# A change to a kernel

A Trainium2 kernel in raw Bass. Each change is traced through the code before it is run; then its result is given, and at the end why.

## The inputs

From the reference program:

~~~python
D_MODEL = 1024
BATCH = 1
SEQ = 256
DEPTH = 2
LRU_WIDTH = 512
LRU_BLOCKS = 8
LRU_BLOCK = LRU_WIDTH // LRU_BLOCKS
LRU_C = 8.0
CONV_WIDTH = 4
RWKV_HEADS = 8
RWKV_HEAD = 64
RWKV_WIDTH = RWKV_HEADS * RWKV_HEAD
W_LORA = 64
A_LORA = 64
G_LORA = 128
LN_X_EPS = 1e-5 * RWKV_HEAD
MLSTM_HEADS = 8
MLSTM_HEAD = 128
MLSTM_WIDTH = MLSTM_HEADS * MLSTM_HEAD
MLSTM_CHUNK = 128
D_FF = 2816
N_EXPERTS = 8
TOP_K = 2
EXPERT_BLOCK = 256
RMS_EPS = 1e-6
EVEN_IN = 2 * LRU_WIDTH + 3 * RWKV_WIDTH + W_LORA + A_LORA + G_LORA
ODD_IN = 2 * MLSTM_WIDTH + 2 * MLSTM_HEADS
kernel_name = 'hybrid_rglru_rwkv7_mlstm_moe'
~~~

The reference program's inputs, by name, type and shape:

~~~text
x: float32 [1, 256, 1024]
l0_norm_mix: float32 [1024]
l0_w_in: float32 [1024, 2816]
l0_conv_w: float32 [4, 512]
l0_conv_b: float32 [512]
l0_gate_a_w: float32 [8, 64, 64]
l0_gate_a_b: float32 [512]
l0_gate_x_w: float32 [8, 64, 64]
l0_gate_x_b: float32 [512]
l0_lru_lambda: float32 [512]
l0_shift_mu: float32 [1792]
l0_w0: float32 [512]
l0_w_up: float32 [64, 512]
l0_a0: float32 [512]
l0_a_up: float32 [64, 512]
l0_g_up: float32 [128, 512]
l0_k_k: float32 [512]
l0_k_a: float32 [512]
l0_r_k: float32 [8, 64]
l0_ln_x_w: float32 [512]
l0_ln_x_b: float32 [512]
l0_w_out: float32 [1024, 1024]
l0_norm_ffn: float32 [1024]
l0_ffn_w1: float32 [1024, 2816]
l0_ffn_w3: float32 [1024, 2816]
l0_ffn_w2: float32 [2816, 1024]
l1_norm_mix: float32 [1024]
l1_w_in: float32 [1024, 2064]
l1_conv_w: float32 [4, 1024]
l1_conv_b: float32 [1024]
l1_wq: float32 [8, 128, 128]
l1_wk: float32 [8, 128, 128]
l1_wv: float32 [8, 128, 128]
l1_ig_b: float32 [8]
l1_fg_b: float32 [8]
l1_mh_norm_w: float32 [1024]
l1_w_out: float32 [1024, 1024]
l1_norm_ffn: float32 [1024]
l1_router: float32 [1024, 8]
l1_moe_w1: float32 [8, 1024, 2816]
l1_moe_w3: float32 [8, 1024, 2816]
l1_moe_w2: float32 [8, 2816, 1024]
final_norm: float32 [1024]
~~~

## The kernel

This version passes the check below. Parts that the changes do not touch are left out, as marked.

~~~python
from contextlib import ExitStack
import numpy as np
import concourse.bass as bass
from concourse import mybir
ALU = mybir.AluOpType
ACT = mybir.ActivationFunctionType
AX = mybir.AxisListType
F32 = mybir.dt.float32
I32 = mybir.dt.int32
U32 = mybir.dt.uint32
U8 = mybir.dt.uint8
P = 128
T = 256
D = 1024
KD = D // P
CH = T // P
F = 2816
NF = F // P
RS = NF // 2
GROUPS = [(0, 4), (4, 8), (8, 11)]
E = 8
HD = 64
LV = 7
# ... lines 24 to 29 stand in the diff
                  ("l0_gate_x_b", 4), ("l0_lru_lambda", 4), ("l0_shift_mu", 14), ("l0_w0", 4),
                  ("l0_a0", 4), ("l0_k_k", 4), ("l0_k_a", 4), ("l0_r_k", 4), ("l0_ln_x_w", 4),
                  ("l0_ln_x_b", 4), ("l0_norm_ffn", 8), ("l1_norm_mix", 8), ("l1_conv_w", 32),
                  ("l1_conv_b", 8), ("l1_mh_norm_w", 8), ("l1_norm_ffn", 8), ("final_norm", 8)]:
    VECS[_name] = NV
    NV += _n
IDENT, BLK, ONES, MEAN_D, MEAN_H, BLKM, SU, IU, SL, IOTA, ROWS, EPS = [P * i for i in range(12)]
# ... lines 37 to 61 left out
def hybrid_rglru_rwkv7_mlstm_moe(nc, A, out):
    ctx = ExitStack()
    with ctx:
        def sb(name, shape, dt=F32):
            return ctx.enter_context(nc.sbuf_tensor(name, shape, dt))
        def sem(name):
            return ctx.enter_context(nc.semaphore(name))
        REG = RS * D
        W = sb("W", [P, 3 * REG])
        RA, RB, RC = 0, REG, 2 * REG
        x = sb("x", [P, KD, T])
        xn = sb("xn", [P, KD, T])
        SN = 12900
        S = sb("S", [P, SN])
# ... lines 76 to 80 left out
        ps = ctx.enter_context(nc.psum_tensor("ps", [P, 8, 512], F32))
        def view(buf, start, pattern, /, **dims):
            n = 1
            for v in dims.values():
                n *= v
            return buf[:, start:start + n].rearrange(pattern, **dims)
        def col(name, j):
            return vec[:, VECS[name] + j:VECS[name] + j + 1]
        def con(at, rows=slice(0, P), n=P):
            return cf[rows, at:at + n]
        WIN_BLOCKS = [(20, 2), (12, 4), (8, 4), (16, 4), (0, 4), (4, 4)]
        win = []
        at = RA
# ... lines 94 to 102 left out
        at = 0
        def take(n):
            nonlocal at
            at += n
            assert at <= SN
            return at - n
# ... lines 109 to 151 left out
        w1r = view(W, RA, "p (k n) -> p k n", k=KD, n=RS * P)
        w3r = view(W, RB, "p (k n) -> p k n", k=KD, n=RS * P)
        w2r = view(W, RC, "p (s n) -> p s n", s=RS, n=D)
# ... lines 155 to 166 left out
        at = 0
# ... lines 168 to 173 left out
        enm = view(S, take(512), "p (b t) -> p b t", b=2, t=T)
        CN = view(S, take(512), "p (b t) -> p b t", b=2, t=T)
        kw = view(S, take(256), "p (b t) -> p b t", b=2, t=P)
        qsc = view(S, take(256), "p (b t) -> p b t", b=2, t=P)
        den = view(S, take(512), "p (b t) -> p b t", b=2, t=T)
        wts = S[:, take(8):][:, 0:8]
        gtok = view(S, take(16), "p (c h) -> p c h", c=CH, h=8)
        at0 = take(10 * T)
# ... lines 182 to 207 stand in the diff
        sq_done, mean_done, root_done, xn_done = sem("sq_done"), sem("mean_done"), sem("root_done"), sem("xn_done")
        zeroed = sem("zeroed")
        proj, part, mixed, lgact = sem("proj"), sem("part"), sem("mixed"), sem("lgact")
        omm_done, lora_act, kk_sq, kk_sum, kk_root, kk_ready = [sem(n) for n in
            ("omm_done", "lora_act", "kk_sq", "kk_sum", "kk_root", "kk_ready")]
        z_done, sg_done, am_done, a_done, g_done, g_out, cum_done, e_done = [sem(n) for n in
            ("z_done", "sg_done", "am_done", "a_done", "g_done", "g_out", "cum_done", "e_done")]
        lam_exp, lam_in, sp4_done = sem("lam_exp"), sem("lam_in"), sem("sp4_done")
        conv0, lgate, lgate_out, lth, lth_in, lroot, y_lru = [sem(n) for n in
            ("conv0", "lgate", "lgate_out", "lth", "lth_in", "lroot", "y_lru")]
        ops_done, tr_done, tr_out, pair_done, pair_out, xt_init = [sem(n) for n in
            ("ops_done", "tr_done", "tr_out", "pair_done", "pair_out", "xt_init")]
        zmm, zcp, xmm, xcp = sem("zmm"), sem("zcp"), sem("xmm"), sem("xcp")
        nv_done, nv_out, u_done, u_out, st_done, st_out, y_done, y_out = [sem(n) for n in
            ("nv_done", "nv_out", "u_done", "u_out", "st_done", "st_out", "y_done", "y_out")]
        ln_mm, ln_c, ln_sq, ln_root, bonus_mm, y_rw = [sem(n) for n in
            ("ln_mm", "ln_c", "ln_sq", "ln_root", "bonus_mm", "y_rw")]
        wo_done, res_done = sem("wo_done"), sem("res_done")
        up_done, silu_done, hid_done, down_done = [sem(n) for n in ("up_done", "silu_done", "hid_done", "down_done")]
        gt_done, p1, rows_in, row_g, row_m, rows_done, gtr_done, gtok_out = [sem(n) for n in
            ("gt_done", "p1", "rows_in", "row_g", "row_m", "rows_done", "gtr_done", "gtok_out")]
        xm_out, z_out, conv1, xc_done, qkv_done, qk_out, kv_out = [sem(n) for n in
            ("xm_out", "z_out", "conv1", "xc_done", "qkv_done", "qk_out", "kv_out")]
        bc_done, kq_done, dlog_done, exp_done, masked, wts_done, enm_out, qsc_done, kw_done = [sem(n) for n in
            ("bc_done", "kq_done", "dlog_done", "exp_done", "masked", "wts_done", "enm_out", "qsc_done", "kw_done")]
        cn_done, cn_out, sT_done, nd_done, h_done, hsq_done, hm_done, hroot_done, y1_done = [sem(n) for n in
# ... lines 234 to 243 stand in the diff
        block = ctx.enter_context(nc.Block())
        PAIRS = []
        for b, (j0, n) in enumerate(WIN_BLOCKS):
            for i in range(0, n, 2):
                PAIRS.append((b, i * P, j0 + i))
# ... lines 249 to 252 left out
        def _(sp):
            sp.dma_start(x[:, :, :], A["xT"].rearrange("(k p) t -> p k t", p=P)).then_inc(in_x, 16)
            sp.dma_start(cf[:, :], A["cf"]).then_inc(in_con, 16)
            w = A["l0_w_in"].rearrange("(k p) n -> p k n", p=P)
            for b, (j0, n) in enumerate(WIN_BLOCKS):
                sp.dma_start(win[b], w[:, :, j0 * P:(j0 + n) * P]).then_inc(in_win[b], 16)
                if b == 1:
                    sp.dma_start(small0, A["small0"]).then_inc(in_small0, 16)
            sp.dma_start(wo0, A["l0_w_out"].rearrange("(k p) n -> p k n", p=P)).then_inc(in_wo0, 16)
            def ring(w1, w3, w2, h, wait13, wait2):
                for g, (s0, s1) in enumerate(GROUPS):
                    c0, c1 = (RS * h + s0) * P, (RS * h + s1) * P
                    wait13(g)
                    sp.dma_start(w1r[:, :, s0 * P:s1 * P], w1[:, :, c0:c1]).then_inc(in_w1[g], 16)
                    sp.dma_start(w3r[:, :, s0 * P:s1 * P], w3[:, :, c0:c1]).then_inc(in_w3[g], 16)
                    wait2(g)
                    sp.dma_start(w2r[:, s0:s1, :], w2[:, RS * h + s0:RS * h + s1, :]).then_inc(in_w2[g], 16)
# ... lines 270 to 272 left out
            sp.wait_ge(y_lru, 1)
            sp.wait_ge(y_rw, 2)
            ring(f1, f3, f2, 0, lambda g: None,
                 lambda g: sp.wait_ge(wo_done, 4) if g == 0 else None)
            ring(f1, f3, f2, 1, lambda g: sp.wait_ge(up_done, GROUPS[g][1]),
                 lambda g: sp.wait_ge(down_done, GROUPS[g][1]))
            w = A["l1_w_in"].rearrange("(k p) n -> p k n", p=P)
            sp.wait_ge(up_done, NF)
            sp.dma_start(wgt, A["wgt"].rearrange("p (k n) -> p k n", k=KD)).then_inc(in_xm, 16)
            sp.dma_start(sel, A["sel"].rearrange("p (h n) -> p h n", h=8)).then_inc(in_xm, 16)
            sp.dma_start(wxm, w[:, :, 0:D]).then_inc(in_xm, 16)
            sp.dma_start(wz, w[:, :, D:2 * D]).then_inc(in_z, 16)
# ... lines 285 to 332 stand in the diff
            sp.wait_ge(stored, 16 * KD)
        @block.gpsimd
        def _(pool):
            n = [0]
# ... lines 337 to 345 left out
            for q in range(4):
                ins = nc.gpsimd.tensor_copy(XT[:, q], con(IDENT).unsqueeze(1).broadcast_to([P, 4, P]))
                ins = nc.gpsimd.tensor_copy(X[:, q], con(IDENT).unsqueeze(1).broadcast_to([P, 4, P]))
                ins.then_inc(xt_init, 1)
            pool.wait_ge(res_done, 16)
            nc.gpsimd.memset(xmp[:, :, 0:3], 0.0).then_inc(zeroed, 1)
            for h in range(8):
                pool.wait_ge(exp_done, h + 1)
# ... lines 354 to 365 stand in the diff
                return nc.tensor.matmul(o, l, r, start=start, stop=stop, **kw)
            def norm_mean(i, bank):
                for k in range(KD):
                    pe.wait_ge(sq_done, KD * i + k + 1)
                    ins = mm(ps[:, bank, 0:T], con(MEAN_D), xn[:, k, :], k == 0, k == KD - 1)
# ... lines 371 to 373 left out
            def project(i):
                b, c0, j = PAIRS[i]
                if c0 == 0:
                    pe.wait_ge(in_win[b], 16)
# ... lines 378 to 392 left out
            pe.wait_ge(in_small0, 16)
# ... lines 394 to 450 left out
            for q in range(4):
# ... lines 452 to 458 left out
                bank, = claim(1)
# ... lines 460 to 478 left out
            for c in range(CH):
                if c == 1:
                    pe.wait_ge(st_out, 1)
                for hh in range(8):
                    q, j = 2 * c + hh % 2, hh // 2
                    bank = 0 if c == 0 or hh % 2 else 1
# ... lines 485 to 541 left out
            def up(f):
                h, s = divmod(f, RS)
                g = min(s // 4, 2)
                if s % 4 == 0:
                    pe.wait_ge(in_w1[g], 16 * (h + 1))
                    pe.wait_ge(in_w3[g], 16 * (h + 1))
                if f >= 4:
                    pe.wait_ge(hid_done, f - 3)
                for a, w in enumerate((w1r, w3r)):
                    for k in range(KD):
                        if f == 0 and a == 0:
                            pe.wait_ge(xn_done, KD + k + 1)
                        ins = mm(ps[:, 4 + f % 4, a * T:(a + 1) * T], w[:, k, s * P:(s + 1) * P], xn[:, k, :],
                                 k == 0, k == KD - 1)
                ins.then_inc(up_done, 1)
            def down(f):
                h, s = divmod(f, RS)
                if s % 4 == 0:
                    pe.wait_ge(in_w2[min(s // 4, 2)], 16 * (h + 1))
                pe.wait_ge(hid_done, f + 1)
                for d in range(KD):
                    ins = mm(ps[:, d // 2, (d % 2) * T:(d % 2 + 1) * T], w2r[:, s, d * P:(d + 1) * P], hid0[:, f % 4, :],
                             f == 0 and d % 2 == 0, f == NF - 1, skip_group_check=True)
                ins.then_inc(down_done, 1)
            up(0)
            up(1)
            pe.wait_ge(res_done, 8)
# ... lines 569 to 580 left out
            pe.wait_ge(res_done, 16)
            for i in range(8):
# ... lines 583 to 590 left out
                ins.then_inc(p1, 1)
# ... lines 592 to 631 left out
            for h in range(8):
# ... lines 633 to 638 left out
                mm(ps[:, b0 + 1, T + P:2 * T], kw[:, s, :], con(ONES), True, True).then_inc(cn_done, 1)
# ... lines 640 to 648 left out
                ins.then_inc(nd_done, 1)
            pe.wait_ge(h_done, 8)
            for i in range(4):
                pe.wait_ge(hsq_done, i + 1)
                mm(ps[:, i, :], con(MEAN_H), xc1[:, 2 * i:2 * i + 2, :].rearrange("p j t -> p (j t)"), True, True).then_inc(hm_done, 1)
            pe.wait_ge(hroot_done, 4)
            pe.wait_ge(in_wo1, 16)
            for i in range(4):
                pe.wait_ge(y1_done, 2 * i + 2)
# ... lines 658 to 666 left out
            for c in range(CH):
                for i in range(2):
                    for k in range(4):
                        ins = nc.tensor.transpose(ps[:, 2 * c + i, k * P:(k + 1) * P], xn[:, 4 * i + k, c * P:(c + 1) * P], con(IDENT))
                    ins.then_inc(tk_done, 1)
            pe.wait_ge(sel_done, 1)
            mm(ps[:, 5, 16:24], con(SU), rt[:, 12, :], True, True)
            mm(ps[:, 5, 24:32], con(ONES), rt[:, 12, :], True, False)
# ... lines 675 to 774 stand in the diff
        def _(act):
            n = [0]
            def step(ins):
                n[0] += 1
# ... lines 779 to 781 left out
            act.dma_start(vec[:, :], A["vecs"]).then_inc(in_con, 16)
            act.dma_start(lmf, A["lm"]).then_inc(in_late, 16)
            act.dma_start(gb[:, :], A["gb"]).then_inc(in_late, 16)
            def norm_squares(ready, each):
                for k in range(KD):
                    ready(k)
                    A_(xn[:, k, :], x[:, k, :], ACT.Square).then_inc(sq_done, 1)
            def norm_root(i, bank):
# ... lines 790 to 793 left out
                A_(rs[:, :], ps[:, bank, 0:T], ACT.Sqrt, bias=con(EPS, n=1)).then_inc(root_done, 1)
# ... lines 795 to 800 left out
            def shifted(i):
                act.wait_ge(proj, i + 1)
                act.wait_ge(omm_done, 1)
                for u in range(2):
                    m = MIXAT[PAIRS[i][2] + u]
                    A_(mix[:, m, :], ps[:, i % 4, u * T:(u + 1) * T], ACT.Copy, scale=OMM[:, m:m + 1]).then_inc(part, 1)
# ... lines 807 to 830 left out
            A_(gate_rw[:, :, :].rearrange("p j t -> p (j t)"), ps[:, 4:6, :].rearrange("p b n -> p (b n)"), ACT.Copy).then_inc(g_out, 1)
# ... lines 832 to 840 left out
            for i in (7, 8):
                act.wait_ge(proj, i + 1)
                for u in range(2):
                    A_(lxp[:, 2 * (i - 7) + u, 3:259], ps[:, i % 4, u * T:(u + 1) * T], ACT.Copy).then_inc(lgact, 1)
# ... lines 845 to 848 left out
            def tr_evac(dst, i):
                act.wait_ge(tr_done, i + 1)
                A_(dst[:, i % 2, :, :].rearrange("p j v -> p (j v)"), ps[:, 4 + i % 4, :], ACT.Copy).then_inc(tr_out, 1)
# ... lines 852 to 867 left out
            for lv in range(1, LV):
                for q in range(4):
                    act.wait_ge(zmm, 4 * (lv - 1) + q + 1)
                    A_(Z[:, q].rearrange("p j t -> p (j t)"), ps[:, q, :], ACT.Copy).then_inc(zcp, 1)
            for c in range(CH):
# ... lines 873 to 875 left out
                if c == 1:
                    pairs = ps[:, 1, :].rearrange("p (j u v) -> p j u v", j=4, u=2)
                    A_(RHS[:, c].rearrange("p (j u) v -> p j u v", u=2)[:, :, 0, :], pairs[:, :, 0, :], ACT.Copy)
                    odd = ps[:, 0, :].rearrange("p (j u v) -> p j u v", j=4, u=2)
                    A_(RHS[:, c].rearrange("p (j u) v -> p j u v", u=2)[:, :, 1, :], odd[:, :, 1, :], ACT.Copy).then_inc(nv_out, 1)
                else:
                    A_(RHS[:, c].rearrange("p h v -> p (h v)"), ps[:, c, :], ACT.Copy).then_inc(nv_out, 1)
                act.wait_ge(u_done, c + 1)
                A_(U[:, c].rearrange("p h v -> p (h v)"), ps[:, 2, :], ACT.Copy).then_inc(u_out, 1)
                act.wait_ge(y_done, c + 1)
                for par in range(2):
                    A_(y0[half(par), :, c, :], ps[half(par), 4 + 2 * par + c, :].rearrange("p (j t) -> p j t", j=4),
                       ACT.Copy).then_inc(y_out, 1)
# ... lines 889 to 891 left out
            A_(y0f[:, :, :].rearrange("p j t -> p (j t)"), ps[:, 4:6, :].rearrange("p b n -> p (b n)"), ACT.Sqrt,
               bias=con(EPS + 1, n=1)).then_inc(ln_root, 1)
            act.wait_ge(wo_done, 4)
            norm_squares(lambda k: act.wait_ge(res_done, k + 1), None)
            norm_root(1, 4)
            for f in range(NF):
# ... lines 898 to 900 left out
                A_(sil0[:, f % 4, :], ps[:, 4 + f % 4, 0:T], ACT.Silu).then_inc(silu_done, 1)
            norm_squares(lambda k: act.wait_ge(res_done, 8 + k + 1), None)
# ... lines 903 to 909 left out
            for i in range(4):
                act.wait_ge(p1, i + 1)
                A_(xmp[:, 2 * i:2 * i + 2, 3:259], ps[:, i, :].rearrange("p (u t) -> p u t", u=2), ACT.Copy).then_inc(xm_out, 1)
            for j in range(8):
                act.wait_ge(conv1, j + 1)
                A_(xc1[:, j, :], xc1[:, j, :], ACT.Silu, bias=col("l1_conv_b", j)).then_inc(xc_done, 1)
            for i in range(4):
                act.wait_ge(p1, i + 5)
                A_(zs[:, 2 * i:2 * i + 2, :], ps[:, i, :].rearrange("p (u t) -> p u t", u=2), ACT.Sigmoid).then_inc(z_out, 1)
            act.wait_ge(gtr_done, 1)
            A_(gtok[:, :, :], ps[:, 5, 0:16].rearrange("p (c h) -> p c h", c=CH), ACT.Copy).then_inc(gtok_out, 1)
# ... lines 921 to 923 left out
            for i in range(4):
# ... lines 925 to 927 left out
                A_(k1[:, 2 * i:2 * i + 2, :], ps[:, b0 + 1, :].rearrange("p (u t) -> p u t", u=2), ACT.Copy).then_inc(qk_out, 1)
            for h in range(8):
# ... lines 930 to 937 left out
                A_(enm[:, s, :], ps[:, b0, T:2 * T], ACT.Copy).then_inc(enm_out, 1)
                act.wait_ge(cn_done, h + 1)
                A_(CN[:, s, :], ps[:, b0 + 1, T:2 * T], ACT.Copy).then_inc(cn_out, 1)
# ... lines 941 to 943 left out
            A_(misc[:, 86:87], con(EPS, n=1), ACT.Sqrt)
            act.wait_ge(h_done, 8)
            for i in range(4):
                act.wait_ge(hm_done, i + 1)
                A_(q1[:, 2 * i:2 * i + 2, :], ps[:, i, :].rearrange("p (u t) -> p u t", u=2), ACT.Sqrt, bias=con(EPS, n=1)).then_inc(hroot_done, 1)
# ... lines 949 to 992 stand in the diff
            norm_root(4, 4)
        @block.vector
        def _(dve):
            V = nc.vector
# ... lines 997 to 1012 left out
            def normed(i, name, dst):
                dve.wait_ge(root_done, i + 1)
                step(V.reciprocal(rs[:, :], rs[:, :]))
                for k in range(KD):
                    V.scalar_tensor_tensor(dst[:, k, :], x[:, k, :], col(name, k), rs[:, :], ALU.mult, ALU.mult).then_inc(xn_done, 1)
            dve.wait_ge(in_con, 32)
            mu0 = VECS["l0_shift_mu"]
            V.tensor_scalar(OMM, vec[:, mu0:mu0 + 14], -1.0, 1.0, ALU.mult, ALU.add).then_inc(omm_done, 1)
# ... lines 1021 to 1028 left out
            def shift(i):
                dve.wait_ge(part, 2 * i + 2)
                for u in range(2):
                    m = MIXAT[PAIRS[i][2] + u]
                    V.scalar_tensor_tensor(mix[:, m, 1:T], ps[:, i % 4, u * T:(u + 1) * T - 1],
                                           vec[:, mu0 + m:mu0 + m + 1], mix[:, m, 1:T], ALU.mult, ALU.add).then_inc(mixed, 1)
# ... lines 1035 to 1053 left out
            V.tensor_tensor(DSC, DSC, Gp[:, :, 1, P // 2], ALU.add).then_inc(cum_done, 1)
# ... lines 1055 to 1087 left out
            for q in range(4):
# ... lines 1089 to 1105 left out
                V.tensor_tensor(M[:, q], src, con(SL).unsqueeze(1).broadcast_to([P, 4, P]), ALU.mult).then_inc(pair_out, 1)
# ... lines 1107 to 1146 left out
            for i in range(2):
# ... lines 1148 to 1154 left out
                V.tensor_tensor(xn[:, 4 + 2 * i:6 + 2 * i, :], y1f[:, j0, :], gate_rw[:, j0, :], ALU.mult).then_inc(y_rw, 1)
            def residual(k0, done, count):
                for d in range(4):
                    dve.wait_ge(done, count(d))
                    for u in range(2):
                        V.tensor_tensor(x[:, 2 * d + u, :], x[:, 2 * d + u, :], ps[:, d, u * T:(u + 1) * T], ALU.add).then_inc(res_done, 1)
# ... lines 1161 to 1193 left out
            def normalised(h):
                b0, s = 4 * (h % 2), h % 2
                dve.wait_ge(nd_done, h + 1)
# ... lines 1197 to 1226 left out
            for i in range(4):
# ... lines 1228 to 1232 left out
                for j in (2 * i, 2 * i + 1):
                    V.tensor_tensor(h1[:, j, :], h1[:, j, :], zs[:, j, :], ALU.mult).then_inc(y1_done, 1)
# ... lines 1235 to 1248 left out
            for c in range(CH):
# ... lines 1250 to 1252 left out
                step(V.scalar_tensor_tensor(rt[:, 12 + c, :], iota8, rt[:, 4 + c, 1:2], rt[:, 12 + c, :], ALU.is_equal, ALU.add))
            step(V.tensor_tensor(rt[:, 8:10, :], rt[:, 8:10, :], rt[:, 10:12, :], ALU.add), sel_done)
            dve.wait_ge(pos_done, 1)
            step(V.scalar_tensor_tensor(rt[:, 14:16, :], ps[:, 5, 16:32].rearrange("p (c e) -> p c e", c=CH), 1.0, rt[:, 12:14, :], ALU.add, ALU.mult))
            step(V.tensor_scalar(rt[:, 14:16, :], rt[:, 14:16, :], -1.0, None, ALU.add))
            step(V.reduce_max(rt[:, 6, 2:3], ps[:, 5, 32:40], AX.X))
            step(V.tensor_scalar(rt[:, 6, 3:4], rt[:, 6, 2:3], float(SLOTS), None, ALU.is_gt))
            V.tensor_copy(flag[0:1, 0:1], rt[0:1, 6, 3:4]).then_inc(flag_done, 1)
# ... lines 1261 to 1301 stand in the diff
    def a(name):
        return np.asarray(i[name])
    o = {}
    o["xT"] = np.ascontiguousarray(a("x")[0].T)
    vecs = np.zeros((P, NV), np.float32)
    for name, at in VECS.items():
        v = a(name).reshape(-1, P).T
# ... lines 1309 to 1315 left out
    small[0:HD, 2] = a("l0_w_up").reshape(HD, 4, P)
    small[HD:, 2] = a("l0_a_up").reshape(HD, 4, P)
    small[:, 3] = a("l0_g_up").reshape(P, 4, P)
    o["small0"] = small.reshape(P, 2048)
    o["wqkv"] = np.ascontiguousarray(np.stack([a("l1_wq"), a("l1_wk"), a("l1_wv")]).transpose(2, 0, 1, 3)).reshape(P, 3 * D)
# ... lines 1321 to 1329 stand in the diff
    import concourse.bacc as bacc
    from concourse.bass_utils import run_bass_kernel_spmd
    nc = bacc.Bacc("TRN2", target_bir_lowering=False, num_devices=1)
    arrays = {f"in_{k}": v for k, v in inputs_of(inputs).items()}
    A = {k[3:]: nc.dram_tensor(k, v.shape, mybir.dt.from_np(v.dtype), kind="ExternalInput").ap() for k, v in arrays.items()}
    out = nc.dram_tensor("out_T", (D, T), F32, kind="ExternalOutput").ap()
    hybrid_rglru_rwkv7_mlstm_moe(nc, A, out)
    r = run_bass_kernel_spmd(nc, [arrays], core_ids=[0])
    return np.ascontiguousarray(r.results[0]["out_T"].T).reshape(1, T, D)
~~~

## The check

Each version is built for the chip and then run in the instruction-level simulator with its race detector on. The run must end, and the outputs must be finite and agree with the reference within bounds. A version can fail by a data race, a semaphore race, a deadlock, NaN or inf, wrong values, a read of memory that it has not written, or a refusal by the build. The simulator fills memory that was never written with NaN and refuses most reads of bytes that still belong to an earlier tile. The race detector takes semaphore waits and drains, with what follows from them, as order. Queue order serves between TensorE's matmuls and transposes, except in the row-tile case below; on another engine it does not order a compute instruction's write after an earlier compute instruction's read, whatever the distance. It also counts as data races, when nothing orders them, two engines on one PSUM bank and 32-partition quadrant, reads included; two matmuls from different row tiles of one tiling mode into one bank and quadrant; and two Pool instructions in which different Q7 cores both read or both write the same 16 partitions, the cores being counted from each operand's start partition. A wait on an engine's compute instruction covers its earlier compute instructions. Most reads of SBUF or PSUM bytes last written under another tensor's name are refused, padding included.

## Change 1, to the kernel above

~~~diff
--- before.py
+++ after.py
@@ -24,6 +24,15 @@
 DECAY = float(np.exp(-0.5))
 SLOTS = 96
 PASSES = -(-T // SLOTS)
+HALF = F // 2
+QN = HALF // 4
+NB = QN // 32
+STAGES = 2 * E
+UNITS = STAGES * KD
+TILES = STAGES * NB
+USLOTS = 9
+DSLOTS = 7
+GATHERS = ((0, 2), (2, 5), (5, 8))
 VECS = {}
 NV = 0
 for _name, _n in [("l0_norm_mix", 8), ("l0_conv_w", 16), ("l0_conv_b", 4), ("l0_gate_a_b", 4),
@@ -182,26 +191,34 @@
         row = S[0:8, at0:at0 + 10 * T].rearrange("p (n t) -> p n t", n=10)
         h1 = xn
         at = 0
-        xtok = view(S, take(2048), "p (c n) -> p c n", c=CH, n=D)
-        OH = view(S, take(9 * T), "p (e c s) -> p e c s", e=9, c=CH, s=SLOTS)
-        SG = view(S, take(9 * T), "p (e t) -> p e t", e=9, t=T)
-        OHg = view(S, take(2 * T), "p (b c s) -> p b c s", b=2, c=CH, s=P)
-        xg = view(S, take(2 * KD * SLOTS), "p (b k s) -> p b k s", b=2, k=KD, s=SLOTS)
-        sil = view(S, take(2 * T), "p (b n) -> p b n", b=2, n=2 * SLOTS)
-        hid = view(S, take(4 * T), "p (b f s) -> p b f s", b=4, f=2, s=SLOTS)
-        ye = S[:, take(D):][:, 0:D]
-        at0 = take(8 * 16)
-        rt = S[:, at0:at0 + 128].rearrange("p (n e) -> p n e", n=16)
-        wrt = view(S, take(64), "p (k e) -> p k e", k=KD, e=E)
+        xg = view(S, take(E * KD * SLOTS), "p (e k s) -> p e k s", e=E, k=KD, s=SLOTS)
+        sil = view(S, take(2 * QN), "p (b n) -> p b n", b=2, n=QN)
+        hid = S[:, take(QN):][:, 0:QN]
+        at0 = take(2 * 3 * QN)
+        hidT = view(S, at0, "p (b t n) -> p b t n", b=2, t=3, n=QN)
+        OHg = view(S, at0, "p (e c s) -> p e c s", e=E, c=CH, s=P)
+        SG = view(S, take(E * T), "p (e t) -> p e t", e=E, t=T)
+        OH = view(S, take(CH * E * SLOTS), "p (c e s) -> p c e s", c=CH, e=E, s=SLOTS)
+        xtok = xn[:, :, :].rearrange("p (c k) t -> p c (k t)", c=CH)
+        UN = 2 * 4 * QN
+        w13 = [view(W, UN * i, "p (w q n) -> p w q n", w=2, q=4, n=QN) for i in range(USLOTS)]
+        at1 = UN * USLOTS
+        w2t = [W[:, at1 + D * i:at1 + D * (i + 1)] for i in range(DSLOTS)]
+        at1 += D * DSLOTS
+        ye = W[:, at1:at1 + D]
+        rt = W[:, at1 + D:at1 + D + 128].rearrange("p (n e) -> p n e", n=16)
+        wrt = view(W, at1 + D + 128, "p (k e) -> p k e", k=KD, e=E)
+        assert at1 + D + 192 <= 3 * REG
         gb = sb("gb", [8, 2])
         idx = sb("idx", [P, CH, 8], U32)
         flag = sb("flag", [1, 1], I32)
         in_x, in_con, in_late = sem("in_x"), sem("in_con"), sem("in_late")
-        in_win = [sem(f"in_win{i}") for i in range(6)]
-        in_small0, in_wo0 = sem("in_small0"), sem("in_wo0")
-        in_w1 = [sem(f"in_w1_{g}") for g in range(3)]
-        in_w3 = [sem(f"in_w3_{g}") for g in range(3)]
-        in_w2 = [sem(f"in_w2_{g}") for g in range(3)]
+        in_d = [sem(f"in_d{i}") for i in range(DSLOTS)]
+        in_win, in_small0 = in_d[0:6], in_d[6]
+        in_wo0 = sem("in_wo0")
+        in_u = [sem(f"in_u{i}") for i in range(USLOTS)]
+        in_w1, in_w3, in_w2 = in_u[0:3], in_u[3:6], in_u[6:9]
+        U_BASE, D_BASE = 2, 1
         in_xm, in_z, in_qkv, in_wo1, in_rt = sem("in_xm"), sem("in_z"), sem("in_qkv"), sem("in_wo1"), sem("in_rt")
         stored = sem("stored")
         dve_seq, act_seq, pool_seq = sem("dve_seq"), sem("act_seq"), sem("pool_seq")
@@ -234,10 +251,9 @@
             ("cn_done", "cn_out", "sT_done", "nd_done", "h_done", "hsq_done", "hm_done", "hroot_done", "y1_done")]
         lg_done, tk_done, tk_out, rt_exp_in, rt_exp, sel_done, pos_done, pos_out, slots_done, flag_done = [sem(n) for n in
             ("lg_done", "tk_done", "tk_out", "rt_exp_in", "rt_exp", "sel_done", "pos_done", "pos_out", "slots_done", "flag_done")]
-        oh_done, ohg_done, sgt_done, sg_out, moe_zero = [sem(n) for n in
-            ("oh_done", "ohg_done", "sgt_done", "sg_out", "moe_zero")]
-        m_up, m_silu, m_hid, m_down, m_yout, m_sc, m_add, m_gather, m_xg = [sem(n) for n in
-            ("m_up", "m_silu", "m_hid", "m_down", "m_yout", "m_sc", "m_add", "m_gather", "m_xg")]
+        oh_done, ohg_done, sgt_done, sg_out = [sem(n) for n in ("oh_done", "ohg_done", "sgt_done", "sg_out")]
+        m_u, m_silu, m_hid, m_ht, m_d, m_yout, m_sc, m_add, m_gather, m_xg = [sem(n) for n in
+            ("m_u", "m_silu", "m_hid", "m_ht", "m_d", "m_yout", "m_sc", "m_add", "m_gather", "m_xg")]
         lm_ready = sem("lm_ready")
         x_final, pos_shifted = sem("x_final"), sem("pos_shifted")
         SQ = {"mix0": 0, "ffn0": 1, "mix1": 2, "ffn1": 3, "final": 4}
@@ -285,48 +301,55 @@
             sp.wait_ge(down_done, NF)
             sp.dma_start(wqkv, A["wqkv"].rearrange("p (a h n) -> p a h n", a=3, h=8)).then_inc(in_qkv, 16)
             sp.dma_start(wo1, A["l1_w_out"].rearrange("(k p) n -> p k n", p=P)).then_inc(in_wo1, 16)
-            e1 = A["l1_moe_w1"].rearrange("e (k p) n -> e p k n", p=P)
-            e3 = A["l1_moe_w3"].rearrange("e (k p) n -> e p k n", p=P)
-            e2 = A["l1_moe_w2"].rearrange("e (s p) n -> e p s n", p=P)
-            sp.wait_ge(res_done, 24)
+            u13 = A["moe13"].rearrange("(u p) n -> u p n", p=P)
+            u2 = A["moe2"].rearrange("(u p) n -> u p n", p=P)
+            def load_u(n, u):
+                sp.dma_start(w13[(UNITS * n + u) % USLOTS], u13[u].rearrange("p (w q n) -> p w q n", w=2, q=4)).then_inc(in_u[(UNITS * n + u) % USLOTS], 16)
+            def load_d(n, v):
+                sp.dma_start(w2t[(TILES * n + v) % DSLOTS], u2[v]).then_inc(in_d[(TILES * n + v) % DSLOTS], 16)
+            def refill_up(n, g):
+                for k in range(KD):
+                    u = g * KD + k
+                    if u + USLOTS < UNITS:
+                        sp.wait_ge(m_u, UNITS * n + u + 1)
+                        load_u(n, u + USLOTS)
+            def refill_down(n, pair):
+                for v in (2 * pair + DSLOTS, 2 * pair + 1 + DSLOTS):
+                    if v < TILES:
+                        sp.wait_ge(m_d, NB * E * n + pair + 1)
+                        load_d(n, v)
+            def refills(n):
+                refill_up(n, 0)
+                for g in range(1, STAGES):
+                    refill_up(n, g)
+                    e, h = divmod(g - 1, 2)
+                    for p in range(5) if h == 0 else range(5, NB):
+                        refill_down(n, NB * e + p)
+            sp.wait_ge(p1, 8)
+            for i in (4, 5, 6, 7):
+                load_u(0, i)
+            sp.wait_ge(nd_done, 8)
+            for i in (1, 2, 3):
+                load_u(0, i)
+            sp.wait_ge(y1_done, 8)
+            load_u(0, 0)
+            sp.wait_ge(wo_done, 8)
+            load_u(0, 8)
             sp.dma_start(wrt, A["wrt"].rearrange("p (k e) -> p k e", k=KD)).then_inc(in_rt, 16)
-            def load13(g, e, h, w, dst, s):
-                s0, s1 = GROUPS[g]
-                sp.dma_start(dst[:, :, s0 * P:s1 * P], w[e, :, :, (RS * h + s0) * P:(RS * h + s1) * P]).then_inc(s[g], 16)
-            def load2(g, e, h):
-                s0, s1 = GROUPS[g]
-                sp.dma_start(w2r[:, s0:s1, :], e2[e, :, RS * h + s0:RS * h + s1, :]).then_inc(in_w2[g], 16)
-            def half0(e, ge, first):
-                for g in range(3):
-                    if not first:
-                        sp.wait_ge(m_up, ge * RS + (8, 10, 11)[g])
-                    load13(g, e, 0, e1, w1r, in_w1)
-                    load13(g, e, 0, e3, w3r, in_w3)
-                    if not first:
-                        sp.wait_ge(m_down, ge * RS + (8, 10, 11)[g])
-                    load2(g, e, 0)
-            def half1(e, ge):
-                for g in range(3):
-                    sp.wait_ge(m_up, ge * RS + RS + (2, 4, 6)[g])
-                    load13(g, e, 1, e1, w1r, in_w1)
-                    load13(g, e, 1, e3, w3r, in_w3)
-                    sp.wait_ge(m_down, ge * RS + RS + (2, 4, 6)[g])
-                    load2(g, e, 1)
-            sp.wait_ge(wo_done, 8)
-            half0(0, 0, True)
-            with sp.Fori(0, E - 1) as e:
-                half1(e, e)
-                half0(e + 1, e + 1, False)
-            half1(E - 1, E - 1)
+            for v in range(DSLOTS):
+                load_d(0, v)
+            refills(0)
             sp.wait_ge(flag_done, 1)
             over = sp.value_load(flag[0:1, 0:1], min_val=0, max_val=1)
             with sp.If(over != 0):
                 for n in range(1, PASSES):
-                    half0(0, E * n, False)
-                    with sp.Fori(0, E - 1) as e:
-                        half1(e, e + E * n)
-                        half0(e + 1, e + (E * n + 1), False)
-                    half1(E - 1, E * n + E - 1)
+                    sp.wait_ge(m_u, UNITS * n)
+                    for i in range(USLOTS):
+                        load_u(n, i)
+                    sp.wait_ge(m_d, NB * E * n)
+                    for v in range(DSLOTS):
+                        load_d(n, v)
+                    refills(n)
             for k in range(KD):
                 sp.wait_ge(xn_done, 4 * KD + k + 1)
                 sp.dma_start(out[k * P:(k + 1) * P, :], xn[:, k, :]).then_inc(stored, 16)
@@ -354,12 +377,6 @@
                 b = h % 2
                 nc.gpsimd.tensor_tensor(dmat[:, b, :].rearrange("p (c t) -> p c t", c=CH), dmat[:, b, :].rearrange("p (c t) -> p c t", c=CH),
                                         con(IU).unsqueeze(1).broadcast_to([P, CH, P]), ALU.mult).then_inc(masked, 1)
-            pool.wait_ge(res_done, 24)
-            nc.gpsimd.memset(OH[:, E, :, :], 0.0).then_inc(moe_zero, 1)
-            nc.gpsimd.memset(SG[:, 0, :], 0.0).then_inc(moe_zero, 1)
-            nc.gpsimd.memset(ye, 0.0).then_inc(m_yout, 1)
-            for s in (m_up, m_hid, m_down):
-                pool.sem_inc(s, RS)
         @block.tensor
         def _(pe):
             def mm(o, l, r, start, stop, **kw):
@@ -675,100 +692,109 @@
             mm(ps[:, 5, 24:32], con(SU), rt[:, 13, :], False, True)
             mm(ps[:, 5, 32:40], con(ONES), rt[:, 12, :], True, False)
             mm(ps[:, 5, 32:40], con(ONES), rt[:, 13, :], False, True).then_inc(pos_done, 1)
-            def gather_matrices(n):
-                for e in range(E):
-                    pe.wait_ge(ohg_done, E * n + e + 1)
-                    if e >= 2:
-                        pe.wait_ge(sg_out, E * n + e - 1)
+            def gather(n, i):
+                e0, e1 = GATHERS[i]
+                pe.wait_ge(oh_done, 2 * n + (1 if i == 0 else 2))
+                o, w = (e1 - e0) * SLOTS, KD * n * len(GATHERS)
+                for k in range(KD):
+                    if i == 0:
+                        bank, at = k // 2, (k % 2) * o
+                    else:
+                        bank, at = 6 + k % 2, 0
+                        if k >= 2:
+                            pe.wait_ge(m_xg, 20 * n + 4 + 8 * (i - 1) + k - 1)
+                        elif i == 2:
+                            pe.wait_ge(m_xg, 20 * n + 12)
                     for c in range(CH):
-                        ins = nc.tensor.transpose(ps[:, 6 + e % 2, c * P:(c + 1) * P], OHg[:, e % 2, c, :], con(IDENT))
+                        ins = mm(ps[:, bank, at:at + o], xtok[:, c, k * P:(k + 1) * P],
+                                 OH[:, c, e0:e1, :].rearrange("p e s -> p (e s)"), c == 0, c == 1)
+                    if i or k % 2:
+                        ins.then_inc(m_gather, 1)
+            def scatter_matrices(n):
+                pe.wait_ge(ohg_done, n + 1)
+                for i in range(4):
+                    if i >= 2:
+                        pe.wait_ge(sg_out, 4 * n + i - 1)
+                    for u in range(2):
+                        for c in range(CH):
+                            ins = nc.tensor.transpose(ps[:, 6 + i % 2, u * T + c * P:u * T + (c + 1) * P], OHg[:, 2 * i + u, c, :], con(IDENT))
                     ins.then_inc(sgt_done, 1)
-            def gather(e, gx):
-                pe.wait_ge(m_add, gx * 2)
-                for k in range(KD):
-                    for c in range(CH):
-                        ins = mm(ps[:, 2 + k // 4, (k % 4) * SLOTS:(k % 4 + 1) * SLOTS], xtok[:, c, k * P:(k + 1) * P],
-                                 OH[:, e, c, :], c == 0, c == 1)
-                ins.then_inc(m_gather, 1)
-            def scatter(e, ge, gx, r):
+            def scatter(n, e, r):
                 if r == 0:
-                    pe.wait_ge(m_yout, ge + 1)
-                    pe.wait_ge(m_xg, gx + 1)
-                else:
-                    pe.wait_ge(m_add, gx * 2 + 1)
+                    pe.wait_ge(m_yout, E * n + e + 1)
+                pe.wait_ge(m_hid, 3 * (STAGES * n + min(2 * e + 3, STAGES - 1)) + 1 + r)
                 for d in range(4):
-                    ins = mm(ps[:, 2 + d // 2, (d % 2) * T:(d % 2 + 1) * T], ye[:, (4 * r + d) * P:(4 * r + d + 1) * P],
+                    ins = mm(ps[:, 2 * r + d // 2, (d % 2) * T:(d % 2 + 1) * T], ye[:, (4 * r + d) * P:(4 * r + d + 1) * P],
                              SG[:, e, :], True, True)
                 ins.then_inc(m_sc, 1)
-            def expert(e, ge, gx, b):
-                def landed(s, f):
-                    h, slot = divmod(f, RS)
-                    if slot % 4 == 0:
-                        pe.wait_ge(s[min(slot // 4, 2)], (ge * 2 + (h + 3)) * 16)
-                def up(p):
-                    pe.wait_ge(m_hid, ge * RS + p + 9)
-                    for u in range(2):
-                        f = 2 * p + u
-                        landed(in_w1, f)
-                        landed(in_w3, f)
-                    for a, w in enumerate((w1r, w3r)):
-                        for u in range(2):
-                            s0 = (2 * p + u) % RS * P
-                            o = a * T + u * SLOTS
-                            for k in range(KD):
-                                ins = mm(ps[:, 4 + p % 4, o:o + SLOTS], w[:, k, s0:s0 + P], xg[:, b, k, :], k == 0, k == KD - 1)
-                    ins.then_inc(m_up, 1)
-                def down(p):
-                    pe.wait_ge(m_hid, ge * RS + p + 12)
-                    for turn in range(3):
-                        if turn < 2:
-                            landed(in_w2, 2 * p + turn)
-                        for g in range(4):
-                            i, odd = divmod(g, 2)
-                            u, t = (odd, 1) if turn == 2 else (turn, 2 * odd)
-                            ins = mm(ps[32 * g:32 * g + 32, turn // 2, :], hid[:, p % 4, u, 32 * t:32 * t + 32],
-                                     w2r[:, (2 * p + u) % RS, 512 * i:512 * (i + 1)], p == 0 and turn != 1, p == RS - 1 and turn != 0,
-                                     skip_group_check=True)
-                    ins.then_inc(m_down, 1)
-                pe.wait_ge(m_xg, gx + 1)
-                up(0)
-                up(1)
-                for p in range(RS):
-                    if p + 2 < RS:
-                        up(p + 2)
-                    if p == 0:
-                        pe.wait_ge(m_yout, ge + 1)
-                    down(p)
-                    if p in (1, 3):
-                        scatter(e, ge, gx, p // 2)
-                    if p == 6:
-                        gather(e + 1, gx + 1)
+            def up(n, g):
+                e = g // 2
+                if n or g:
+                    pe.wait_ge(m_hid, 3 * (STAGES * n + g))
+                if g >= 4 and g % 2 == 0:
+                    pe.wait_ge(m_add, 2 * (E * n + e - 1))
+                if g in (4, 10):
+                    pe.wait_ge(m_xg, 20 * n + (12 if g == 4 else 20))
+                for k in range(KD):
+                    if g == 0 and k % 2 == 0:
+                        pe.wait_ge(m_xg, 20 * n + k // 2 + 1)
+                    u = UNITS * n + g * KD + k
+                    pe.wait_ge(in_u[u % USLOTS], 16 * (U_BASE + u // USLOTS + 1))
+                    for t in range(3):
+                        for w in range(2):
+                            for q in range(4):
+                                ins = mm(ps[32 * q:32 * q + 32, 2 * t + w, 0:QN], xg[:, e, k, 32 * t:32 * t + 32],
+                                         w13[u % USLOTS][:, w, q, :], k == 0, k == KD - 1)
+                    ins.then_inc(m_u, 1)
+            def down(n, e, p):
+                if p == 0:
+                    pe.wait_ge(m_ht, 3 * (STAGES * n + 2 * e + 1))
+                    pe.wait_ge(m_yout, E * n + e)
+                if p == 5:
+                    pe.wait_ge(m_ht, 3 * (STAGES * n + 2 * e + 2))
+                for turn in range(3):
+                    if turn < 2:
+                        v = TILES * n + 2 * NB * e + 2 * p + turn
+                        pe.wait_ge(in_d[v % DSLOTS], 16 * (D_BASE + v // DSLOTS + 1))
+                    for g in range(4):
+                        i, odd = divmod(g, 2)
+                        u, t = (odd, 1) if turn == 2 else (turn, 2 * odd)
+                        h, b = divmod(2 * p + u, NB)
+                        v = TILES * n + 2 * NB * e + 2 * p + u
+                        ins = mm(ps[32 * g:32 * g + 32, 6 + turn // 2, :], hidT[:, h, t, 32 * b:32 * b + 32],
+                                 w2t[v % DSLOTS][:, 512 * i:512 * (i + 1)], p == 0 and turn != 1, p == NB - 1 and turn != 0,
+                                 skip_group_check=True)
+                ins.then_inc(m_d, 1)
             def experts(n):
-                pe.wait_ge(sg_out, E * (n + 1))
-                with pe.Fori(0, E // 2) as i:
-                    for b in range(2):
-                        expert(i * 2 + b, i * 2 + (b + E * n), i * 2 + (b + (E + 1) * n), b)
+                gather(n, 0)
+                up(n, 0)
+                scatter_matrices(n)
+                gather(n, 1)
+                up(n, 1)
+                gather(n, 2)
+                pe.wait_ge(m_xg, 20 * n + 20)
+                for p in range(5):
+                    down(n, 0, p)
+                for e in range(E):
+                    if e < E - 1:
+                        up(n, 2 * e + 2)
+                    for p in range(5, NB):
+                        down(n, e, p)
+                    if e < E - 1:
+                        up(n, 2 * e + 3)
+                        for p in range(5):
+                            down(n, e + 1, p)
+                            if p in (1, 2):
+                                scatter(n, e, p - 1)
                 for r in range(2):
-                    scatter(E, E * (n + 1), (E + 1) * n + E, r)
+                    scatter(n, E - 1, r)
             pe.wait_ge(tk_out, 4)
-            gather_first = [(k, c) for k in range(KD) for c in range(CH)]
-            pe.wait_ge(oh_done, 1)
-            for k, c in gather_first:
-                ins = mm(ps[:, 2 + k // 4, (k % 4) * SLOTS:(k % 4 + 1) * SLOTS], xtok[:, c, k * P:(k + 1) * P], OH[:, 0, c, :], c == 0, c == 1)
-            ins.then_inc(m_gather, 1)
-            gather_matrices(0)
-            pe.wait_ge(moe_zero, 2)
             experts(0)
             pe.wait_ge(flag_done, 1)
             over = pe.value_load(flag[0:1, 0:1], min_val=0, max_val=1)
             with pe.If(over != 0):
                 for n in range(1, PASSES):
-                    pe.wait_ge(oh_done, n + 1)
-                    pe.wait_ge(m_add, (2 * E + 2) * n)
-                    for k, c in gather_first:
-                        ins = mm(ps[:, 2 + k // 4, (k % 4) * SLOTS:(k % 4 + 1) * SLOTS], xtok[:, c, k * P:(k + 1) * P], OH[:, 0, c, :], c == 0, c == 1)
-                    ins.then_inc(m_gather, 1)
-                    gather_matrices(n)
+                    pe.wait_ge(m_add, 2 * E * n)
                     experts(n)
             norm_mean(4, 4)
         @block.scalar
@@ -949,44 +975,59 @@
             act.wait_ge(wo_done, 8)
             norm_squares(lambda k: act.wait_ge(res_done, 16 + k + 1), None)
             norm_root(3, 4)
+            act.wait_ge(tk_done, 4)
             for u in range(4):
-                act.wait_ge(tk_done, u + 1)
                 A_(xtok[:, u // 2, (u % 2) * 512:(u % 2 + 1) * 512], ps[:, u, :], ACT.Copy).then_inc(tk_out, 1)
             act.wait_ge(rt_exp_in, 1)
             A_(rt[:, 6, 0:2], rt[:, 6, 0:2], ACT.Exp).then_inc(rt_exp, 1)
-            def gather_matrices(n):
-                for e in range(E):
-                    act.wait_ge(sgt_done, E * n + e + 1)
-                    A_(SG[:, e + 1, :], ps[:, 6 + e % 2, 0:T], ACT.Copy).then_inc(sg_out, 1)
-            def gathered(b, gx):
-                act.wait_ge(m_gather, gx + 1)
-                A_(xg[:, b, :, :].rearrange("p (a k) s -> p a (k s)", a=2), ps[:, 2:4, 0:4 * SLOTS], ACT.Copy).then_inc(m_xg, 1)
-            def expert(ge, gx, b):
-                for p in range(RS):
-                    act.wait_ge(m_up, ge * RS + p + 12)
-                    act.wait_ge(m_hid, ge * RS + p + 11)
-                    A_(sil[:, p % 2, :], ps[:, 4 + p % 4, 0:2 * SLOTS], ACT.Silu).then_inc(m_silu, 1)
-                    if p == 8:
-                        gathered(1 - b, gx + 1)
-                act.wait_ge(m_down, ge * RS + 22)
+            def gathered(n, i):
+                e0, e1 = GATHERS[i]
+                if i == 0:
+                    for b in range(4):
+                        act.wait_ge(m_gather, 20 * n + b + 1)
+                        A_(xg[:, e0:e1, 2 * b:2 * b + 2, :].rearrange("p e k s -> p k e s"),
+                           ps[:, b, 0:2 * (e1 - e0) * SLOTS].rearrange("p (k e s) -> p k e s", k=2, e=e1 - e0), ACT.Copy).then_inc(m_xg, 1)
+                else:
+                    for k in range(KD):
+                        act.wait_ge(m_gather, 20 * n + 4 + 8 * (i - 1) + k + 1)
+                        A_(xg[:, e0:e1, k, :], ps[:, 6 + k % 2, 0:(e1 - e0) * SLOTS].rearrange("p (e s) -> p e s", e=e1 - e0), ACT.Copy).then_inc(m_xg, 1)
+            def scatter_matrices(n):
+                for i in range(4):
+                    act.wait_ge(sgt_done, 4 * n + i + 1)
+                    A_(SG[:, 2 * i:2 * i + 2, :].rearrange("p e t -> p (e t)"), ps[:, 6 + i % 2, :], ACT.Copy).then_inc(sg_out, 1)
+            def gate(n, g):
+                act.wait_ge(m_u, KD * (STAGES * n + g + 1))
+                for t in range(3):
+                    i = 3 * (STAGES * n + g) + t
+                    if i >= 2:
+                        act.wait_ge(m_hid, i - 1)
+                    A_(sil[:, i % 2, :], ps[:, 2 * t, 0:QN], ACT.Silu).then_inc(m_silu, 1)
+            def expert_out(n, e):
+                act.wait_ge(m_d, NB * (E * n + e + 1))
+                if n or e:
+                    act.wait_ge(m_sc, 2 * (E * n + e))
                 for i in range(2):
                     for b2 in range(2):
-                        ins = A_(ye[64 * b2:64 * b2 + 64, 512 * i:512 * (i + 1)], ps[64 * i:64 * i + 64, b2, :], ACT.Copy)
+                        ins = A_(ye[64 * b2:64 * b2 + 64, 512 * i:512 * (i + 1)], ps[64 * i:64 * i + 64, 6 + b2, :], ACT.Copy)
                 ins.then_inc(m_yout, 1)
             def experts(n):
-                with act.Fori(0, E // 2) as i:
-                    for b in range(2):
-                        expert(i * 2 + (b + E * n), i * 2 + (b + (E + 1) * n), b)
-            act.wait_ge(m_yout, 1)
-            gathered(0, 0)
-            gather_matrices(0)
+                gathered(n, 0)
+                gate(n, 0)
+                scatter_matrices(n)
+                gathered(n, 1)
+                gate(n, 1)
+                gathered(n, 2)
+                for e in range(E):
+                    if e < E - 1:
+                        gate(n, 2 * e + 2)
+                    expert_out(n, e)
+                    if e < E - 1:
+                        gate(n, 2 * e + 3)
             experts(0)
             act.wait_ge(flag_done, 1)
             over = act.value_load(flag[0:1, 0:1], min_val=0, max_val=1)
             with act.If(over != 0):
                 for turn in range(1, PASSES):
-                    gathered(0, (E + 1) * turn)
-                    gather_matrices(turn)
                     experts(turn)
             act.wait_ge(x_final, 1)
             norm_squares(lambda k: None, None)
@@ -1261,41 +1302,51 @@
             def gather_matrices(n):
                 for e in range(E):
                     for c in range(CH):
-                        ins = V.tensor_scalar(OH[:, e, c, :], con(IOTA, n=SLOTS), rt[:, 14 + c, e:e + 1], None, ALU.is_equal)
-                    if e == 0:
+                        ins = V.tensor_scalar(OH[:, c, e, :], con(IOTA, n=SLOTS), rt[:, 14 + c, e:e + 1], None, ALU.is_equal)
+                    if e in (1, E - 1):
                         ins.then_inc(oh_done, 1)
-                    if E * n + e >= 2:
-                        dve.wait_ge(sgt_done, E * n + e - 1)
+                for e in range(E):
                     for c in range(CH):
-                        ins = V.tensor_scalar(OHg[:, e % 2, c, :], con(ROWS), rt[:, 14 + c, e:e + 1], rt[:, 8 + c, e:e + 1], ALU.is_equal, ALU.mult)
-                    ins.then_inc(ohg_done, 1)
-            def add(gx, r):
-                dve.wait_ge(m_sc, gx * 2 + (r + 1))
+                        ins = V.tensor_scalar(OHg[:, e, c, :], con(ROWS), rt[:, 14 + c, e:e + 1], rt[:, 8 + c, e:e + 1], ALU.is_equal, ALU.mult)
+                ins.then_inc(ohg_done, 1)
+            def add(n, e, r):
+                dve.wait_ge(m_sc, 2 * (E * n + e) + r + 1)
                 V.tensor_tensor(x[:, 4 * r:4 * r + 4, :].rearrange("p d t -> p (d t)"), x[:, 4 * r:4 * r + 4, :].rearrange("p d t -> p (d t)"),
-                                ps[:, 2:4, :].rearrange("p b n -> p (b n)"), ALU.add).then_inc(m_add, 1)
-            def expert(ge, gx):
-                for p in range(RS):
-                    dve.wait_ge(m_silu, ge * RS + p + 1)
-                    dve.wait_ge(m_down, ge * RS + p + 9)
-                    V.tensor_tensor(hid[:, p % 4, :, :].rearrange("p f s -> p (f s)"), sil[:, p % 2, :], ps[:, 4 + p % 4, T:T + 2 * SLOTS], ALU.mult).then_inc(m_hid, 1)
-                    if p in (3, 5):
-                        add(gx, (p - 3) // 2)
+                                ps[:, 2 * r:2 * r + 2, :].rearrange("p b n -> p (b n)"), ALU.add).then_inc(m_add, 1)
+            def hidden(n, g):
+                e, h = divmod(g, 2)
+                for t in range(3):
+                    i = 3 * (STAGES * n + g) + t
+                    dve.wait_ge(m_silu, i + 1)
+                    if i:
+                        dve.wait_ge(m_ht, i)
+                    V.tensor_tensor(hid, sil[:, i % 2, :], ps[:, 2 * t + 1, 0:QN], ALU.mult).then_inc(m_hid, 1)
+                    dve.wait_ge(m_hid, i + 1)
+                    if t == 0:
+                        if g == 0:
+                            dve.wait_ge(sgt_done, 4 * (n + 1))
+                        if g >= 2:
+                            dve.wait_ge(m_d, NB * (E * n + e - 1) + (NB if h else 6))
+                    V.transpose(hidT[:, h, t, :], hid).then_inc(m_ht, 1)
             def experts(n):
-                with dve.Fori(0, E // 2) as i:
-                    for b in range(2):
-                        expert(i * 2 + (b + E * n), i * 2 + (b + (E + 1) * n))
-                for r in range(2):
-                    add((E + 1) * n + E, r)
+                hidden(n, 0)
+                hidden(n, 1)
+                for e in range(E):
+                    if e < E - 1:
+                        hidden(n, 2 * e + 2)
+                        hidden(n, 2 * e + 3)
+                    for r in range(2):
+                        add(n, e, r)
             gather_matrices(0)
             experts(0)
-            dve.wait_ge(m_add, 2 * E + 2)
+            dve.wait_ge(m_add, 2 * E)
             over = dve.value_load(flag[0:1, 0:1], min_val=0, max_val=1)
             with dve.If(over != 0):
                 for turn in range(1, PASSES):
                     step(V.tensor_scalar(rt[:, 14:16, :], rt[:, 14:16, :], -float(SLOTS), None, ALU.add), pos_shifted)
                     gather_matrices(turn)
                     experts(turn)
-                    dve.wait_ge(m_add, (2 * E + 2) * (turn + 1))
+                    dve.wait_ge(m_add, 2 * E * (turn + 1))
             V.memset(misc[:, 90:91], 0.0).then_inc(x_final, 1)
             normed(4, "final_norm", xn)
 def inputs_of(i):
@@ -1321,9 +1372,12 @@
     o["wgt"] = np.ascontiguousarray(a("l1_w_in")[:, 2 * D:].reshape(KD, P, 16).transpose(1, 0, 2)).reshape(P, KD * 16)
     o["wrt"] = np.ascontiguousarray(a("l1_router").reshape(KD, P, E).transpose(1, 0, 2)).reshape(P, KD * E)
     o["gb"] = np.ascontiguousarray(np.stack([a("l1_ig_b"), a("l1_fg_b")], 1))
-    for name in ("l0_w_in", "l0_w_out", "l0_ffn_w1", "l0_ffn_w3", "l0_ffn_w2", "l1_w_in", "l1_w_out",
-                 "l1_moe_w1", "l1_moe_w3", "l1_moe_w2"):
+    for name in ("l0_w_in", "l0_w_out", "l0_ffn_w1", "l0_ffn_w3", "l0_ffn_w2", "l1_w_in", "l1_w_out"):
         o[name] = np.ascontiguousarray(a(name))
+    w13 = np.stack([a(name).reshape(E, KD, P, 4, 2, QN).transpose(0, 4, 1, 2, 3, 5) for name in ("l1_moe_w1", "l1_moe_w3")], 4)
+    o["moe13"] = np.ascontiguousarray(w13).reshape(UNITS * P, 8 * QN)
+    w2 = a("l1_moe_w2").reshape(E, 4, 2, NB, 32, D).transpose(0, 2, 3, 1, 4, 5)
+    o["moe2"] = np.ascontiguousarray(w2).reshape(TILES * P, D)
     o["cf"], o["lm"], o["sel"] = constants()
     return o
 def kernel(**inputs):
~~~

### Trace

1. Hunks in order.
 - Constants: QN=352, NB=11, STAGES=16, UNITS=128, TILES=176, 9 up slots, 7 down slots, GATHERS.
 - Layout: `xg`, `sil`, `hid`, `hidT`/`OHg`, `SG`, `OH` in S; `xtok` over `xn`; `w13`, `w2t`, `ye`, `rt`, `wrt` in W; `in_u`/`in_d` shared with the older names.
 - Semaphores: `m_u`, `m_ht`, `m_d` replace `m_up`, `m_down`; `moe_zero` goes.
 - SP: unit loads and refills.
 - Pool: memsets and `sem_inc` removed.
 - PE: gather (banks 0-3, then 6/7), scatter matrices (6/7), up (0-5), down (6/7), scatter (0-3).
 - ACT: `gathered`, `gate`, `expert_out`.
 - DVE: one-hot matrices, `hidden` with a transpose, `add`.
 - Host: `moe13`, `moe2`.

2. Space. S: 6144+704+352+2112+2048+1536 = 12896, within SN=12900. `OHg` needs 2048 of the 2112 that it shares with `hidT`. W: 9*2816=25344, +7168=32512, +1024+192=33728, against 3*REG=33792. Both assertions hold.

3. Host layout against indices. The `moe13` order is e, h, k, partition, w, q, n, and unit `g*KD+k` with g=2e+h picks it. Feature = 704q+352h+n. In `moe2`, tile 22e+11h+b has row 32q+j = feature 704q+352h+32b+j. The 32x32 block transpose puts feature j of `hid[32q+s, 32b+j]` at `hidT[32q+j, .., 32b+s]`, which agrees: the Trainium skill (VectorE: DVE Perf Modes) says DVE transposes blocks independently. 352=11*32, so the blocks are whole.

4. Semaphore bases. Each dense `in_w1[g]`, `in_w3[g]`, `in_w2[g]` gets 16 twice, so U_BASE=2. Each of `in_win`, `in_small0` gets 16 once, so D_BASE=1. Unit 0 waits `in_u[0]`>=48, unit 9 waits 64, and the refill of unit 9 waits `m_u`>=1, after PE passed 48. The counts agree.

5. Early loads. Slots 4-7 cover W 11264..22528 after `p1`>=8; slots 1-3 follow `nd_done`; slot 0 follows `y1_done`; slot 8 and the down slots follow `wo_done`>=8. The views of layer 1 in W are on lines left out, so what those bytes hold cannot be checked here.

6. `xtok` over `xn`: could an ACT copy overwrite data still to be transposed? `act.wait_ge(tk_done, 4)` now precedes all four copies, and every transpose is counted in `tk_done`. PE then waits `tk_out`>=4 before gathering. That closes it.

7. First gather, n=0, i=0: `o`=192. k=0,1 go to bank 0, k=2,3 to bank 1, k=4,5 to bank 2, k=6,7 to bank 3, with `m_gather` 1..4. PE had waited `oh_done`>=1, set after experts 0 and 1. The DVE reads of bank 5 (positions) come before that increment, so bank 5 is free for `up`. ACT copies bank b after `m_gather`>=b+1 and raises `m_xg` to b+1.

8. Does `up(0,0)` leave banks 1-3 alone until ACT has copied them? At k=0, `if n or g` is false and g<4, so the only waits are `pe.wait_ge(m_xg, 20 * n + k // 2 + 1)`, value 1, and `in_u[0]`>=48, a DMA count. `m_xg`=1 says that bank 0 has been copied. The matmuls of k=0 then run over t=0..2 and w=0..1 into `ps[32*q:32*q+32, 2*t+w, 0:QN]`, that is banks 0,1,2,3,4,5, all with start=True. Bank 1 is written right after bank 0, while ACT's copy b=1 reads `ps[:, 1, 0:384]` after waiting only `m_gather`>=2. Nothing orders that read before the write. Banks 2 and 3 are the same, with `m_xg` 3 and 4 asked for only at k=4 and k=6. The columns overlap (0:352 against 0:384), and even disjoint columns would count: the Trainium skill (PSUM — Partial Sum Buffer) makes two engines in one bank and quadrant a collision. The wait protects the SBUF operand `xg[:, 0, k, :]` and not the banks. This is a definite unordered PSUM pair, and it would also destroy the gathered data of k=2..7 if PE wins.

9. Scatter matrices then second gather. `scatter_matrices(0)` writes banks 6,7,6,7 with waits `sg_out`>=1 before i=2 and >=2 before i=3. Then `gather(0,1)` waits `oh_done`>=2, and at k=0 and k=1 neither `if k >= 2` nor `elif i == 2` fires. Its k=0 matmul writes bank 6 while ACT may still be copying the third pair from bank 6 (`sg_out` 3), and k=1 does the same to bank 7 (`sg_out` 4). `up` is not between them and `m_hid` is not waited there. A second unordered pair.

10. Third gather: k=0 waits `m_xg`>=12, all copies of the second gather, and k=2 waits 13. Before `down`, PE waits `m_xg`>=20, so banks 6/7 are free there.

11. Deadlock question. DVE `hidden(0,0)` raises `m_hid` to 1 before waiting `sgt_done`>=4. ACT's third `gate` copy needs `m_hid`>=1, then it serves `scatter_matrices`, PE reaches `sgt_done` 4, and DVE transposes. `up(0,1)` needs `m_hid`>=3, which follows. No cycle in the opening.

12. Middle trip, e=1: `hidden` g=4 waits `m_d`>=11*1+6=17, which PE reaches after pair 5 of expert 1; `up(0,4)` comes before that pair and waits `m_hid`>=12 and `m_add`>=2, from expert 0. `scatter(0,0,0)` waits `m_hid`>=10 (stage 3, t=0), which frees banks 0,1; r=1 waits 11, which frees 2,3. These hold. `add` of expert 0 follows hidden 3 in DVE order. `expert_out(0,1)` waits `m_sc`>=2 and `m_d`>=22, and the next down start waits `m_yout`.

13. Last trip, e=7: no `up` follows, PE takes pairs 5-10, and `scatter(0,7,0)` waits `m_yout`>=8 and `m_hid`>=46 (min gives stage 15). `m_add` ends at 16, which DVE waits for.

14. Weighing. The layouts, counts and queue cycle hold in the printed lines. Two PSUM pairs have no order: `up(0,0)` into banks 1-3 against `gathered(0,0)`, met first, and `gather(0,1)` into banks 6/7 against the ACT scatter-matrix copies. Neither depends on the left-out lines, and the race detector goes by waits. Wrong or NaN values could follow, but the race should be reported first. The forecast is a data race on PSUM.

Verdict before the run: it fails with a data race (chance of passing: 3 in 100).

### Result

The version failed with a data race.

~~~text
PsumBankConflict: PSUM bank conflict (core 0): PE WRITE(ps) and the earlier Activation READ(ps) both use PSUM bank 1, partitions 0-31, and nothing orders them: the earlier instruction is Activation instruction #252 and engine PE is only synchronized with Activation instructions through #251.
Prior Instruction I-18368 : ACT Activation wait:S[m_gather]>=2 out=[dt.float32@S_set+192:[[12900, 128], [96, 2], [768, 2], [1, 96]]] in=[dt.float32@ps_set+512:[[4096, 128], [1, 384]], 0, 1, 0] func=ActivationFunctionType.Copy  update:S[m_xg]++1
Current Instruction I-3923 :  PE Matmult out=[dt.float32@ps_set+512:[[4096, 32], [1, 352]]] in=[dt.float32@W_set+1408:[[33792, 128], [1, 352]], dt.float32@S_set:[[12900, 128], [1, 32]]] start_tensor_calc=True stop_tensor_calc=False tile_size=(128, 32) tile_position=(0, 0) 
~~~

## Trying a fix

Step 8 found it: Activation #252 is the copy of bank 1 after `m_gather`>=2, and PE, synchronized through #251, writes bank 1 in `up(0, 0)`. Step 9's pair is mended too, with two printed slips: `scatter(0, 7, r)` lacks `m_add`; `refills` omits expert 7's pairs 5 to 7.

~~~diff
--- before.py
+++ after.py
@@ -321,5 +321,5 @@
             def refills(n):
                 refill_up(n, 0)
-                for g in range(1, STAGES):
+                for g in range(1, STAGES + 1):
                     refill_up(n, g)
                     e, h = divmod(g - 1, 2)
@@ -704,4 +704,6 @@
                         if k >= 2:
                             pe.wait_ge(m_xg, 20 * n + 4 + 8 * (i - 1) + k - 1)
+                        elif i == 1:
+                            pe.wait_ge(sg_out, 4 * n + 3 + k)
                         elif i == 2:
                             pe.wait_ge(m_xg, 20 * n + 12)
@@ -724,4 +726,6 @@
                     pe.wait_ge(m_yout, E * n + e + 1)
                 pe.wait_ge(m_hid, 3 * (STAGES * n + min(2 * e + 3, STAGES - 1)) + 1 + r)
+                if e == E - 1:
+                    pe.wait_ge(m_add, 2 * (E * n + e))
                 for d in range(4):
                     ins = mm(ps[:, 2 * r + d // 2, (d % 2) * T:(d % 2 + 1) * T], ye[:, (4 * r + d) * P:(4 * r + d + 1) * P],
@@ -737,6 +741,6 @@
                     pe.wait_ge(m_xg, 20 * n + (12 if g == 4 else 20))
                 for k in range(KD):
-                    if g == 0 and k % 2 == 0:
-                        pe.wait_ge(m_xg, 20 * n + k // 2 + 1)
+                    if g == 0 and k == 0:
+                        pe.wait_ge(m_xg, 20 * n + 4)
                     u = UNITS * n + g * KD + k
                     pe.wait_ge(in_u[u % USLOTS], 16 * (U_BASE + u // USLOTS + 1))
~~~

All four copies now precede `up(n, 0)`, and `sg_out` 3 and 4 free banks 6 and 7. `m_add`>=14 frees banks 0 to 3 for the last scatter and orders the adds to `x`. The added trip loads tiles 171 to 175; its `refill_up` loads nothing. The awaited copies and adds need no later PE work, so no cycle appears. Early loads into W rest on left-out lines and remain the main risk. Chance of passing: 80 in 100.

The patched version passed the check.

The run confirms the patch as a whole; no hunk was tested alone, nor was it run on a chip. It cures the race and gives up the overlap of `up(n, 0)` with the copies of banks 1 to 3. For r=0, `m_add`>=14 is more than banks 0 and 1 need: 13 would do, 14 is for r=1. Whether the pass showed the `over` branch at work is unknown.

## Why change 1 failed

A wait before a matmul must free the PSUM bank written, not only the SBUF operand read. Before the change, gathers used banks 2 and 3 and `up` banks 4 to 7, so these never met.

On a chip, if the two accesses overlap in time, the Trainium skill's page "PSUM — Partial Sum Buffer" states a collision that can return wrong read data. Losing the race would also overwrite gathered values (not run).

The trace in hindsight. The forecast was right; step 8 decided it. Step 9's pair also holds, and `pe.wait_ge(sg_out, 4 * n + 3 + k)` closes it in the patched version.

Step 13 is false: "PE takes pairs 5-10". Old `refills` stops at pair 81, loading tiles through 170. Tiles 171 to 175 never load, so pair 8, turn 1 of expert 7 hangs (not run). "`m_add` ends at 16" is false: it would stop at 14. The step also missed that `m_hid`>=46 precedes expert 6's adds, so the last scatter could write banks still being read; the patched version adds `m_add`>=14.

Step 14 is false: "The layouts, counts and queue cycle hold", and "Two PSUM pairs have no order" leaves out this third one.

Step 5 rested on left-out lines; the patched version keeps those loads and passed, which settles them for the simulator.

To carry over. When gather results and matmul outputs come to share PSUM banks, list every bank that the first loop trip writes and require the evacuation of each bank before the first write to that bank. When a refill schedule is written as shifted stages, also count its last block against the last tile.
